# A change to a kernel

A Trainium2 kernel in raw Bass. Each change is traced through the code before it is run; then its result is given, and at the end why.

## The inputs

From the reference program:

~~~python
D_MODEL = 1024
BATCH = 1
SEQ = 512
DEPTH = 2
N_EVEN = (DEPTH + 1) // 2
N_ODD = DEPTH // 2
EPS = 1e-6
NEG_INF = -1e30
A_GROUPS = 4
A_GROUP_DIM = 128
A_CHUNK = 128
A_WIDTH = A_GROUPS * A_GROUP_DIM
B_HEADS = 8
B_KV_HEADS = 2
B_HEAD_DIM = 64
B_WIDTH = B_HEADS * B_HEAD_DIM
B_KV_WIDTH = B_KV_HEADS * B_HEAD_DIM
CMP_BLOCK = 32
CMP_STRIDE = 16
CMP_HIDDEN = 128
SLC_BLOCK = 64
SLC_TOPK = 16
WINDOW = 512
Q_BLOCK = 128
N_BRANCH = 3
MIX_WIDTH = A_WIDTH + B_WIDTH
EVEN_IN = 2 * A_WIDTH + B_WIDTH + 6 * B_KV_WIDTH + N_BRANCH * B_HEADS
EVEN_SPLITS = [int(c) for c in np.cumsum([A_WIDTH, A_WIDTH, B_WIDTH] + [B_KV_WIDTH] * 6)]
C_HEADS = 8
C_HEAD_DIM = 128
C_WIDTH = C_HEADS * C_HEAD_DIM
C_CHUNK = 64
ODD_IN = 4 * C_WIDTH
P_HEADS = 8
P_QDIM = 256
P_NKEYS = 128
P_TOPK = 16
P_EXPERTS = P_NKEYS * P_NKEYS
P_TOK_BLOCK = 128
kernel_name = "hybrid_gmlp_nsa_hgrn2_peer"
_drawn_inputs = setup_inputs
def setup_inputs(seed: int = 0) -> dict:
    key = jax.random.key(seed)
    ks = jax.random.split(key, 24)
    nrm = lambda k, shape, sc: jax.random.normal(k, shape, jnp.float32) * sc
    gain = lambda k, shape: 1.0 + 0.02 * jax.random.normal(k, shape, jnp.float32)
    return {
        "x": nrm(ks[0], (BATCH, SEQ, D_MODEL), 1.0),
        "norm_mix": gain(ks[1], (DEPTH, D_MODEL)),
        "norm_ffn": gain(ks[2], (DEPTH, D_MODEL)),
        "final_norm": gain(ks[3], (D_MODEL,)),
        "even_w_in": nrm(ks[4], (N_EVEN, D_MODEL, EVEN_IN), D_MODEL ** -0.5),
        "gmlp_ln_w": gain(ks[5], (N_EVEN, A_WIDTH)),
        "gmlp_w_s": nrm(ks[6], (N_EVEN, A_GROUPS, A_CHUNK, A_CHUNK), A_CHUNK ** -0.5),
        "gmlp_b_s": gain(ks[7], (N_EVEN, A_GROUPS, A_CHUNK)),
        "nsa_cmp_pos": nrm(ks[8], (N_EVEN, CMP_BLOCK, B_HEAD_DIM), 0.1),
        "nsa_ck_w1": nrm(ks[9], (N_EVEN, CMP_BLOCK * B_HEAD_DIM, CMP_HIDDEN), (CMP_BLOCK * B_HEAD_DIM) ** -0.5),
        "nsa_ck_w2": nrm(ks[10], (N_EVEN, CMP_HIDDEN, B_HEAD_DIM), CMP_HIDDEN ** -0.5),
        "nsa_cv_w1": nrm(ks[11], (N_EVEN, CMP_BLOCK * B_HEAD_DIM, CMP_HIDDEN), (CMP_BLOCK * B_HEAD_DIM) ** -0.5),
        "nsa_cv_w2": nrm(ks[12], (N_EVEN, CMP_HIDDEN, B_HEAD_DIM), CMP_HIDDEN ** -0.5),
        "even_w_out": nrm(ks[13], (N_EVEN, MIX_WIDTH, D_MODEL), MIX_WIDTH ** -0.5),
        "odd_w_in": nrm(ks[14], (N_ODD, D_MODEL, ODD_IN), D_MODEL ** -0.5),
        "hgrn_lower_bounds": nrm(ks[15], (DEPTH, C_WIDTH), 0.1),
        "hgrn_norm_w": gain(ks[16], (N_ODD, C_WIDTH)),
        "odd_w_out": nrm(ks[17], (N_ODD, C_WIDTH, D_MODEL), C_WIDTH ** -0.5),
        "peer_w_q": nrm(ks[18], (DEPTH, D_MODEL, P_HEADS * P_QDIM), D_MODEL ** -0.5),
        "peer_keys": nrm(ks[19], (DEPTH, P_HEADS, 2, P_NKEYS, P_QDIM // 2), (P_QDIM // 2) ** -0.5),
        "peer_u": nrm(ks[20], (DEPTH, P_EXPERTS, D_MODEL), D_MODEL ** -0.5),
        "peer_v": nrm(ks[21], (DEPTH, P_EXPERTS, D_MODEL), P_HEADS ** -0.5),
    }
def setup_inputs(seed=0):
    import zlib
    import numpy as np
    out = dict(_drawn_inputs(seed))
    spreads = {}
    factors = {'final_norm': 3.001, 'gmlp_ln_w': 2.728, 'hgrn_lower_bounds': 4.699, 'hgrn_norm_w': 3.397}
    for name, (base, spread) in spreads.items():
        noise = np.random.default_rng([zlib.crc32(name.encode()), seed]).standard_normal(out[name].shape)
        drawn = base * np.exp(spread * noise) if base else spread * noise
        out[name] = __import__('jax').numpy.asarray(drawn.astype(out[name].dtype))
    for name, factor in factors.items():
        out[name] = (out[name] * factor).astype(out[name].dtype)
    return out
~~~

## The kernel

This version passes the check below. Parts that the changes do not touch are left out, as marked.

~~~python
import concourse.bass as bass
from concourse import mybir
from contextlib import ExitStack
D_MODEL = 1024
SEQ = 512
DEPTH = 2
P = 128
TB = SEQ // P
KC = D_MODEL // P
EPS = 1e-6
NEG = -1e30
A_GROUPS = 4
B_HEADS = 8
HD = 64
CMP_BLOCK = 32
CMP_STRIDE = 16
N_CMP = (SEQ - CMP_BLOCK) // CMP_STRIDE + 1
# ... lines 18 to 20 left out
C_HEADS = 8
LEVELS = 7
P_HEADS = 8
TOPK = 16
NKEYS = 128
ROW = 2 * D_MODEL
NBUF = 8
GRP = 4
class Event:
    def __init__(self, sem, prime=2):
        self.sem, self.prime = sem, prime
# ... lines 32 to 35 left out
        self.eng, self.sem, self.n = eng, sem, 0
# ... lines 37 to 43 left out
def build(nc, x, wcol_mix, w_ffn, w_fin, w_even, ln_w, ws_t, b_s, pos, ck1, ck2, cv1, cv2, w_out_e,
# ... lines 45 to 50 left out
    AXX = mybir.AxisListType.X
    ds = bass.ds
    with ExitStack() as ctx:
        def sb(name, shape, dt=fp32):
            return ctx.enter_context(nc.sbuf_tensor(name, shape, dt))
# ... lines 56 to 58 left out
        def event(name, prime=2):
            e = Event(sem(name), prime)
            events.append(e)
            return e
        RA = sb("region_a", [P, KC * W_EVEN])
        RG = sb("region_g", [P, NBUF * ROW])
        RH = sb("region_h", [P, KC * SEQ])
        RC = sb("region_c", [P, 5632])
        X = sb("x_res", [P, TB + 1, D_MODEL])
        ident_z = sb("ident_z", [P, 2 * P])
        ident = ident_z[:, 0:P]
# ... lines 70 to 77 left out
        PS = ctx.enter_context(nc.psum_tensor("ps", [P, 8, 512], fp32))
        def carve(region, at, *shape):
            n = 1
            for s in shape:
                n *= s
            v = region[:, at:at + n]
            if len(shape) == 2:
                v = v.rearrange("p (a b) -> p a b", a=shape[0])
            if len(shape) == 3:
                v = v.rearrange("p (a b c) -> p a b c", a=shape[0], b=shape[1])
            return v
# ... lines 89 to 99 left out
        hT = carve(RH, 0, KC, SEQ)
        We = carve(RA, 0, KC, W_EVEN)
        tg = taker(RG)
        w_out_sb = tg(KC, D_MODEL)
# ... lines 104 to 106 left out
        vcd = tg(2, SEQ)
        tc = taker(RC)
        xnS = tc(2, D_MODEL)
        kT = tc(2, SEQ)
        vsw = tc(TB, 2, P)
        gates = tc(TB, 24)
        gu = tc(SEQ)
        gv = tc(SEQ)
        kvc = X[:, TB, :].rearrange("p (a b) -> p a b", a=2)
        alibi_c = tc(TB, N_CMP)
        valid_c = tc(TB, N_CMP)
        bs_sb = sb("bs_sb", [P, A_GROUPS])
        mean = sb("mean", [P, 4])
        w2s = sb("w2s", [P, 2, HD])
        pos_sb = sb("pos_sb", [P, CMP_BLOCK // 2])
        posb = sb("posb", [P, 2])
        hid = sb("hid", [P, 2, 2 * N_CMP])
        kcmp = sb("kcmp", [P, N_CMP])
# ... lines 125 to 144 stand in the diff
        wo_odd = carve(RG, 0, KC, D_MODEL)
        og = taker(RG, 8192 + KC * SEQ)
        qs, kk, bb, fg, gs, iS, sigm, ob = (og(SEQ) for _ in range(8))
        oc2 = taker(RC)
        dE = oc2(2, SEQ)
        qE = oc2(2, SEQ)
        kE = oc2(2, SEQ)
        attn = oc2(SEQ)
        kdT = oc2(SEQ)
        qd = oc2(SEQ)
        kd = oc2(SEQ)
        eb = oc2(SEQ)
        Sst = sb("state", [P, TB - 1, P])
        hgw = X[:, TB, :]
        lb = sb("lb", [P, 2, 8])
        lbst = sb("lbst", [P, 2, 2])
        lbraw = sb("lbraw", [P, 2, 8])
        wq = carve(RA, 0, KC, 2 * D_MODEL)
# ... lines 163 to 199 left out
        x_in, we_in, small_in, w1_in, wout_in = (sem(n) for n in ("x_in", "we_in", "small_in", "w1_in", "wout_in"))
        dup_in = sem("dup_in")
        wq_in, ffn_in, lb_in = sem("wq_in"), sem("ffn_in"), sem("lb_in")
        slab_in = [sem("slab_in0"), sem("slab_in1")]
        fin_in, stored = sem("fin_in"), [sem("stored0"), sem("stored1")]
        ss_ready, rs_ready = event("ss_ready"), event("rs_ready")
        xn_ready, xT_done, hT_ready = event("xn_ready"), event("xT_done"), event("hT_ready")
        fm_done, fm_out = event("fm_done"), event("fm_out")
        tm_done, uv_out, vsw_out = event("tm_done"), event("uv_out"), event("vsw_out")
        ln_ss, ln_rs, ln_done = event("ln_ss"), event("ln_rs"), event("ln_done")
        mix_done, a_ready, aT_done, aT_out = event("mix_done"), event("a_ready"), event("aT_done"), event("aT_out")
        posb_done, posb_out, hid_done, hid_out, cmp_done, cmp_out = (
            event(n) for n in ("posb_done", "posb_out", "hid_done", "hid_out", "cmp_done", "cmp_out"))
        q_staged, gate_sig = event("q_staged"), event("gate_sig")
        sc_done, z_ready, ec_ready, pc_ready, p_ready, pT_done, pT_out, pv_done, o_ready = (
# ... lines 215 to 220 stand in the diff
            event(n) for n in ("sig_ready", "fg_ready", "lf_ready", "dd_ready", "e_ready", "qe_ready",
                               "ke_ready", "lv_out"))
        lv_done = event("lv_done", 4)
        og_final = event("og_final")
        i_out, kds_ready, ebe_ready, kd_ready, kdT_done, kdT_out, kv_done, s_ready, oi_done, osq_ready = (
            event(n) for n in ("i_out", "kds_ready", "ebe_ready", "kd_ready", "kdT_done", "kdT_out", "kv_done",
                               "s_ready", "oi_done", "osq_ready"))
        oss_ready, ors_ready, og_ready, ogT_done, ogT_out = (
            event(n) for n in ("oss_ready", "ors_ready", "og_ready", "ogT_done", "ogT_out"))
        qk_ready = event("qk_ready")
        pxn_ready, pxT_done, pxT_out = event("pxn_ready"), event("pxT_done"), event("pxT_out")
        rq_done, rq_out, rqT_done, rqT_out, rs_done, rs_out = (
            event(n) for n in ("rq_done", "rq_out", "rqT_done", "rqT_out", "rs_done", "rs_out"))
        routed, gexp_in, gexp_out = event("routed"), event("gexp_in"), event("gexp_out")
        dots_ready, gelu_ready, w_ready, diag_ready = (
            event(n) for n in ("dots_ready", "gelu_ready", "w_ready", "diag_ready"))
        slot_done = event("slot_done", NBUF)
# ... lines 238 to 240 left out
        def after(eng, ev, n):
            v = ev.at(n)
            if isinstance(v, int):
                eng.wait_ge(ev.sem, v)
            else:
                r = eng.to_reg(v)
                eng.wait_ge(primed, 1)
                eng.wait_ge(ev.sem, r)
        def reached(eng, s, v):
            if isinstance(v, int):
                eng.wait_ge(s, v)
            else:
                r = eng.to_reg(v)
                eng.wait_ge(primed, 1)
                eng.wait_ge(s, r)
        def bc(ap, n):
            shape = list(ap.shape)
            return ap.unsqueeze(len(shape)).broadcast_to(shape + [n])
# ... lines 259 to 262 left out
        UNITS = 8
        def unit(i):
            return i // 2, i % 2
        LAYER_SLOTS = TB * P_HEADS * TOPK
        LAYER_UNITS = TB * P_HEADS
        @block.sync
        def _(sp):
            for e in events:
                sp.sem_inc(e.sem, e.prime)
            sp.sem_inc(primed, 1)
            sp.dma_start(X[:, 0:TB, :], x.rearrange("(b p) d -> p b d", p=P)).then_inc(x_in, 16)
# ... lines 274 to 276 left out
            sp.dma_start(ws_sb, ws_t).then_inc(small_in, 16)
            sp.dma_start(pos_sb[:], pos).then_inc(small_in, 16)
            sp.dma_start(w2s[:, 0, :], ck2).then_inc(small_in, 16)
            sp.dma_start(w2s[:, 1, :], cv2).then_inc(small_in, 16)
# ... lines 281 to 287 stand in the diff
                    src = kvc[g * HD:(g + 1) * HD, kv, :]
# ... lines 289 to 296 stand in the diff
            sp.dma_start(wrow, w_ffn[0:1, :].partition_broadcast(P)).then_inc(ffn_in, 16)
            after(sp, acc_out, TB - 1)
            sp.dma_start(hgw, hg_w.partition_broadcast(P)).then_inc(lb_in, 16)
            sp.dma_start(slab[:, 0, :], w_odd[0]).then_inc(slab_in[0], 16)
            sp.dma_start(slab[:, 1, :], w_odd[1]).then_inc(slab_in[1], 16)
            sp.dma_start(wq, w_q[1]).then_inc(wq_in, 16)
            sp.dma_start(keysT, keys[1]).then_inc(wq_in, 16)
            with sp.Fori(0, C_HEADS // 2 - 1) as hp:
                for e in range(2):
                    after(sp, pr_done, hp * 2 + e)
                    sp.dma_start(slab[:, e, :], w_odd[ds(hp * 2 + (e + 2), 1)].rearrange("o p n -> (o p) n")
                                 ).then_inc(slab_in[e], 16)
            after(sp, pr_done, C_HEADS - 1)
            sp.dma_start(wo_odd, w_out_o).then_inc(wout_in, 16)
# ... lines 311 to 320 left out
        def _(pool):
# ... lines 322 to 328 left out
            pool.sem_inc(half_set, 1)
# ... lines 330 to 359 left out
            pool.sem_inc(consts, 1)
# ... lines 361 to 365 left out
            pool.sem_inc(rs_ready.sem, 1)
            for tb in range(TB):
                after(pool, ln_ss, tb)
                inverse_root(mean[:], rstd[:, 4:8], 4, P)
                pool.sem_inc(ln_rs.sem, 1)
            def peer(layer):
                after(pool, ss_ready, 1 + 2 * layer)
                inverse_root(stat[:, 0:TB], rstd[:, 0:TB], TB, D_MODEL)
                pool.sem_inc(rs_ready.sem, 1)
# ... lines 375 to 388 left out
            pool.sem_inc(rs_ready.sem, 1)
            link.reset()
            with pool.Fori(0, C_HEADS) as h:
                for lev in range(LEVELS):
# ... lines 393 to 397 left out
                    k_ = kk.rearrange(left, h=2, l=n)[:, :, 0, :]
                    e_ = dE[:, lev % 2, :].rearrange(left, h=2, l=n)[:, :, 0, :]
                    g.tensor_tensor(o_, k_, e_, ALU.mult).then_inc(ke_ready.sem, 1)
                after(pool, oss_ready, h)
                inverse_root(mean[:], rstd[:, 4:8], 4, P)
                pool.sem_inc(ors_ready.sem, 1)
# ... lines 404 to 407 left out
            pool.sem_inc(rs_ready.sem, 1)
        @block.scalar
        def _(act):
# ... lines 411 to 414 left out
            for ch in range(8):
                after(act, fm_done, ch)
                dst = qT[:, ch, :] if ch < 4 else (kvc[:, ch - 4, :] if ch < 6 else kT[:, ch - 6, :])
                a.activation(dst, PS[:, 6 + ch % 2, :], ACT.Copy).then_inc(fm_out.sem, 1)
            for tb in range(TB):
# ... lines 420 to 425 left out
                a.activation(gates[:, tb, :], PS[:, 3 * (tb % 2) + 2, 256:280], ACT.Copy).then_inc(vsw_out.sem, 1)
                after(act, aT_done, tb)
                a.activation(mixT[:, 0:4, tb * P:(tb + 1) * P], v3(PS[:, 7, :], 4), ACT.Copy).then_inc(aT_out.sem, 1)
            after(act, vsw_out, TB - 1)
            link(a.activation(gates.rearrange("p a b -> p (a b)"), gates.rearrange("p a b -> p (a b)"), ACT.Sigmoid))
            act.sem_inc(gate_sig.sem, 1)
            after(act, posb_done, 0)
            link(a.activation(posb[:], PS[:, 0, 0:2], ACT.Copy))
            after(act, hid_done, 0)
            for kv in range(2):
                i = a.activation(hid[:, kv, :], PS[:, 1, kv * 64:kv * 64 + 2 * N_CMP], ACT.Gelu_apprx_tanh,
                                 bias=posb[:, kv:kv + 1])
            i.then_inc(hid_out.sem, 1)
            after(act, cmp_done, 0)
            a.activation(kcmp[:], PS[:, 2, 0:N_CMP], ACT.Copy)
            a.activation(vcmp[:], PS[0:N_CMP, 3, 0:2 * HD], ACT.Copy).then_inc(cmp_out.sem, 1)
            with act.Fori(0, 4) as c:
# ... lines 443 to 467 stand in the diff
                        exps(i + 1)
                after(act, oT_done, c)
                a.activation(mixT[:, ds(c + 4, 1), :].rearrange("p a b -> p (a b)"), PS[:, 4, :],
                             ACT.Copy).then_inc(oT_out.sem, 1)
            def peer(layer):
                U0, R0, S0, B0 = layer * LAYER_UNITS, layer * (LAYER_UNITS + 1), layer * LAYER_SLOTS, layer * (TB + 1)
                G0 = S0 // GRP
                def route(r):
                    after(act, rq_done, r)
                    a.activation(q_sb, v3(PS[:, 4, 0:256], 2), ACT.Copy).then_inc(rq_out.sem, 1)
                    after(act, rqT_done, r)
                    a.activation(qT_sb, v3(PS[:, 5, 0:256], 2), ACT.Copy).then_inc(rqT_out.sem, 1)
                def soft(r):
                    after(act, gexp_in, r)
                    a.activation(gexp, best, ACT.Exp, bias=gstat[:, 0:1],
                                 accum_out=gstat[:, 1:2]).then_inc(gexp_out.sem, 1)
                def diags(e, grp_index, slot_index, grp):
                    after(act, w_ready, grp_index)
                    for k in range(grp * GRP, grp * GRP + GRP):
                        after(act, slot_done, slot_index + (k - NBUF))
                        a.activation(diag[:, k % NBUF, :], ident, ACT.Copy,
                                     scale=wts[:, e * TOPK + k:e * TOPK + k + 1]).then_inc(diag_ready.sem, 1)
                after(act, pxT_done, B0)
                for j in range(2):
                    i = a.activation(hTb[:, 4 * j:4 * j + 4, :], v3(PS[:, 2 + j, :], 4), ACT.Copy)
                i.then_inc(pxT_out.sem, 1)
                route(R0)
                soft(R0)
                def pair(b, u, last):
                    for e in range(2):
                        if last and e == 1:
                            after(act, pxT_done, b + (B0 + 1))
                            after(act, rq_done, u + (R0 + 1))
                            for j in range(2):
                                i = a.activation(hTb[:, 4 * j:4 * j + 4, :], v3(PS[:, 2 + j, :], 4), ACT.Copy)
                            i.then_inc(pxT_out.sem, 1)
                        route(u + (e + 1 + R0))
                        for grp in range(TOPK // GRP):
                            gi = u * (TOPK // GRP) + (e * (TOPK // GRP) + grp + G0)
                            after(act, dots_ready, gi)
                            q0 = e * TOPK + grp * GRP
# ... lines 509 to 515 stand in the diff
                    pair(b, b * P_HEADS + (P_HEADS - 2), True)
            peer(0)
            link.reset()
            link(a.activation(lb[:, 0, :], lb[:, 1, :], ACT.Sigmoid))
            act.sem_inc(lf_ready.sem, 1)
            with act.Fori(0, C_HEADS // 2) as hp:
                for e in range(2):
                    h = hp * 2 + e
                    after(act, pr_done, h)
                    after(act, og_ready, h - 1)
# ... lines 526 to 528 left out
                    a.activation(v3(iS, 4), gi[:, :, 0:P], ACT.Copy).then_inc(i_out.sem, 1)
                    a.activation(v3(dE[:, 1, :], 4), gi[:, :, P:2 * P], ACT.Sigmoid).then_inc(sig_ready.sem, 1)
                    after(act, fg_ready, h)
                    a.activation(bb, fg, ACT.Ln).then_inc(lf_ready.sem, 1)
                    for lev in range(LEVELS):
                        after(act, dd_ready, h * LEVELS + lev)
                        a.activation(dE[:, lev % 2, :], dE[:, lev % 2, :], ACT.Exp).then_inc(e_ready.sem, 1)
                    after(act, kds_ready, h)
# ... lines 537 to 543 stand in the diff
                    a.activation(mixT[:, ds(h, 1), :].rearrange("p a b -> p (a b)"), PS[:, 7, :],
                                 ACT.Copy).then_inc(ogT_out.sem, 1)
            peer(1)
        @block.vector
        def _(dve):
# ... lines 549 to 552 left out
            link(v.memset(slope[:, 0:1], 4.0))
            link(v.memset(slope[:, 1:2], 0.25))
            link(v.tensor_tensor(lb[:, 1, :], lbraw[:, 1, :], lbraw[:, 0, :], ALU.subtract))
            dve.wait_ge(x_in, 16)
            def squares(n):
                for tb in range(TB):
                    link(v.tensor_tensor_reduce(out=xnS[:, tb % 2, :], in0=X[:, tb, :], in1=X[:, tb, :], scale=1.0,
                                                scalar=0.0, op0=ALU.mult, op1=ALU.add, accum_out=stat[:, tb:tb + 1]))
                dve.sem_inc(ss_ready.sem, 1)
            def normed_transposed(layer):
                dve.wait_ge(half_set, 1)
                for tb in range(TB):
# ... lines 565 to 569 left out
                    v.tensor_tensor(hT[:, :, tb * P:(tb + 1) * P],
                                    PS[:, 0:2, :].rearrange("p a (b c) -> p (a b) c", b=4),
                                    bc(wcol[:, layer, :], P), ALU.mult).then_inc(hT_ready.sem, 1)
# ... lines 573 to 576 left out
            for tb in range(TB):
# ... lines 578 to 581 left out
                link(v.tensor_tensor(v3(gvn, 4), v3(gv, 4), bc(mean[:], P), ALU.subtract))
                link(v.tensor_tensor(gsq, gvn, gvn, ALU.mult))
                link(v.tensor_reduce(mean[:], v3(gsq, 4), AXX, ALU.add))
                dve.sem_inc(ln_ss.sem, 1)
                link(v.tensor_tensor(gvn, gvn, lnw, ALU.mult))
                after(dve, ln_rs, tb)
                v.tensor_tensor(v3(gvn, 4), v3(gvn, 4), bc(rstd[:, 4:8], P), ALU.mult).then_inc(ln_done.sem, 1)
                after(dve, mix_done, tb)
                for gr in range(A_GROUPS):
                    last = v.scalar_tensor_tensor(gsq[:, gr * P:(gr + 1) * P], PS[:, 6, gr * P:(gr + 1) * P],
                                                  bs_sb[:, gr:gr + 1], gu[:, gr * P:(gr + 1) * P], ALU.add, ALU.mult)
                last.then_inc(a_ready.sem, 1)
                after(dve, aT_done, tb)
            link.reset()
            after(dve, gate_sig, 0)
            gview = gates.rearrange("p b (e c r) -> p b e c r", e=2, c=4)
# ... lines 598 to 645 stand in the diff
                for tb in range(TB):
                    n = layer * TB + tb
                    after(dve, wo_done, n)
                    p = 2 * (tb % 2)
                    v.tensor_tensor(X[:, tb, :].rearrange("p (a b) -> p a b", a=2),
                                    X[:, tb, :].rearrange("p (a b) -> p a b", a=2), PS[:, p:p + 2, :], ALU.add
# ... lines 652 to 654 left out
            def peer(layer):
                U0, R0, S0, B0 = layer * LAYER_UNITS, layer * (LAYER_UNITS + 1), layer * LAYER_SLOTS, layer * (TB + 1)
# ... lines 657 to 661 left out
                def prologue(b):
# ... lines 663 to 665 left out
                    dve.sem_inc(pxn_ready.sem, 1)
# ... lines 667 to 672 left out
                def scores_in(r):
                    after(dve, rs_done, r)
                    link(v.tensor_copy(s1, v3(PS[:, 6, 0:256], 2)))
                    dve.sem_inc(rs_out.sem, 1)
                    top16(vtop[:, 0, :], itop[:, 0, :], s1[:, 0, :], s2[:, 0, :])
                def second_half():
                    top16(vtop[:, 1, :], itop[:, 1, :], s1[:, 1, :], s2[:, 1, :])
                    link(v.tensor_copy(itopf, itop))
                def candidates(r):
# ... lines 682 to 684 left out
                    dve.sem_inc(gexp_in.sem, 1)
# ... lines 686 to 696 left out
                def gates_of(e, r):
# ... lines 698 to 700 left out
                    dve.sem_inc(routed.sem, 1)
                link(v.tensor_copy(rsb[:], rstd[:, 0:1]))
                link(v.scalar_tensor_tensor(XN2, X[:, 0, :], rsb[:], wrow, ALU.mult, ALU.mult))
                dve.sem_inc(pxn_ready.sem, 1)
# ... lines 705 to 710 left out
                def pair(b, u, last):
                    for e in range(2):
# ... lines 713 to 715 left out
                        for grp in range(TOPK // GRP):
                            gi = u * (TOPK // GRP) + (e * (TOPK // GRP) + grp + G0)
                            for k in range(grp * GRP, grp * GRP + GRP):
                                buf = k % NBUF
                                rounds = TOPK // NBUF
                                reached(dve, gathered[buf],
                                        u * (16 * rounds) + 16 * (rounds * (U0 + e) + k // NBUF + 1))
                                q = e * TOPK + k
                                i = v.tensor_tensor_reduce(out=gath[:, buf, 0:D_MODEL], in0=gath[:, buf, 0:D_MODEL],
                                                           in1=XN, scale=1.0, scalar=0.0, op0=ALU.mult, op1=ALU.add,
                                                           accum_out=dots[:, q:q + 1])
                            link(i)
                            dve.sem_inc(dots_ready.sem, 1)
                            after(dve, gelu_ready, gi)
                            q0 = e * TOPK + grp * GRP
                            v.tensor_tensor(wts[:, q0:q0 + GRP], gact[:, q0:q0 + GRP],
# ... lines 732 to 742 stand in the diff
                with dve.Fori(0, TB) as b:
                    link(v.tensor_copy(XN, XN2))
                    link.reset()
                    with dve.Fori(0, P_HEADS // 2 - 1) as hp:
                        pair(b, b * P_HEADS + hp * 2, False)
                    pair(b, b * P_HEADS + (P_HEADS - 2), True)
                    after(dve, acc_done, b + layer * TB)
                    xb = X[:, ds(b, 1), :].rearrange("p a (c d) -> p (a c) d", c=2)
                    link(v.tensor_tensor(xb, xb, PS[:, 0:2, :], ALU.add))
                    dve.sem_inc(acc_out.sem, 1)
# ... lines 753 to 766 left out
            with dve.Fori(0, C_HEADS // 2) as hp:
                for e in range(2):
# ... lines 769 to 775 left out
                    dve.sem_inc(fg_ready.sem, 1)
# ... lines 777 to 780 left out
                    dve.sem_inc(qk_ready.sem, 1)
# ... lines 782 to 784 left out
                    def distance(lev):
# ... lines 786 to 793 left out
                        v.tensor_tensor(d_[:, :, 1, :], b_[:, :, 1, :], ref, ALU.subtract).then_inc(dd_ready.sem, 1)
                    def evacuate(lev):
# ... lines 796 to 798 left out
                        dve.sem_inc(lv_out.sem, 1)
                    distance(0)
                    for lev in range(LEVELS):
                        n = 1 << lev
                        if lev + 1 < LEVELS:
                            distance(lev + 1)
                        after(dve, e_ready, h * LEVELS + lev)
                        if lev >= 2:
                            after(dve, lv_done, h * (LEVELS + 1) + (lev - 2))
                        v.tensor_tensor(qE[:, lev % 2, :].rearrange(halves, h=2, l=n)[:, :, 1, :],
                                        qs.rearrange(halves, h=2, l=n)[:, :, 1, :],
                                        dE[:, lev % 2, :].rearrange(halves, h=2, l=n)[:, :, 1, :], ALU.mult
                                        ).then_inc(qe_ready.sem, 1)
                        if lev:
                            evacuate(lev - 1)
                    link(v.tensor_tensor(v3(kd, 4), bc(v3(bb, 4)[:, :, P - 1], P), v3(bb, 4), ALU.subtract))
                    dve.sem_inc(kds_ready.sem, 1)
                    evacuate(LEVELS - 1)
                    evacuate(LEVELS)
                    after(dve, ebe_ready, h)
                    link(v.tensor_tensor(kd, kk, kd, ALU.mult))
# ... lines 820 to 829 stand in the diff
                    dve.sem_inc(oss_ready.sem, 1)
                    link(v.tensor_tensor(v3(ob, 4), v3(PS[:, 6, :], 4), v3(gs, 4), ALU.mult))
                    after(dve, ors_ready, h)
                    v.tensor_tensor(v3(ob, 4), v3(ob, 4), bc(rstd[:, 4:8], P), ALU.mult).then_inc(og_ready.sem, 1)
# ... lines 834 to 840 left out
            for b in range(TB):
# ... lines 842 to 844 left out
                v.scalar_tensor_tensor(dst, X[:, b, :], rstd[:, b:b + 1], wfin, ALU.mult, ALU.mult
                                       ).then_inc(og_final.sem, 1)
        @block.tensor
        def _(pe):
# ... lines 849 to 895 left out
            pe.wait_ge(w1_in, 32)
# ... lines 897 to 905 left out
            for kv, src in ((0, kcd), (1, vcd)):
                for j in range(J):
                    sv = src[:, :, 2 * j:2 * j + CMP_STRIDE * (N_CMP - 1) + 1:CMP_STRIDE]
                    i = t.matmul(PS[:, 1, kv * 64:kv * 64 + 2 * N_CMP].rearrange("p (a b) -> p a b", a=2),
                                 w1[:, kv, j * P:(j + 1) * P], sv, start=j == 0, stop=j == J - 1)
            i.then_inc(hid_done.sem, 1)
            after(pe, hid_out, 0)
            for g_ in range(2):
                t.matmul(PS[g_ * HD:(g_ + 1) * HD, 2, 0:N_CMP], w2s[:, 0, :], hid[:, 0, g_ * N_CMP:(g_ + 1) * N_CMP],
                         start=True, stop=True)
                i = t.matmul(PS[0:N_CMP, 3, g_ * HD:(g_ + 1) * HD], hid[:, 1, g_ * N_CMP:(g_ + 1) * N_CMP],
                             w2s[:, 1, :], start=True, stop=True)
            i.then_inc(cmp_done.sem, 1)
            after(pe, cmp_out, 0)
            after(pe, aT_out, TB - 1)
            with pe.Fori(0, 4) as c:
                after(pe, q_staged, c)
# ... lines 923 to 958 stand in the diff
                    i = t.transpose(PS[:, 4, qb * P:(qb + 1) * P], ot[:, qb * P:(qb + 1) * P], ident)
                i.then_inc(oT_done.sem, 1)
            def project_out(layer, w):
                pe.wait_ge(wout_in, 16 * (layer + 1))
                for tb in range(TB):
                    n = layer * TB + tb
                    after(pe, wo_out, n - 2)
                    for j in range(2):
                        for c in range(KC):
                            i = t.matmul(PS[:, 2 * (tb % 2) + j, :], mixT[:, c, tb * P:(tb + 1) * P],
                                         w[:, c, j * 512:(j + 1) * 512], start=c == 0, stop=c == KC - 1)
                    i.then_inc(wo_done.sem, 1)
            after(pe, oT_out, 3)
            project_out(0, w_out_sb)
            def peer(layer):
                U0, R0, S0, B0 = layer * LAYER_UNITS, layer * (LAYER_UNITS + 1), layer * LAYER_SLOTS, layer * (TB + 1)
# ... lines 975 to 1018 left out
                route(R0, 0)
                with pe.Fori(0, TB) as b:
                    after(pe, acc_out, b + (layer * TB - 1))
                    zero_products(True, False)
                    with pe.Fori(0, P_HEADS // 2 - 1) as hp:
                        pair(b, b * P_HEADS + hp * 2, hp * 2, False)
                    pair(b, b * P_HEADS + (P_HEADS - 2), P_HEADS - 2, True)
                    zero_products(False, True).then_inc(acc_done.sem, 1)
            peer(0)
# ... lines 1028 to 1050 stand in the diff
                            after(pe, qe_ready, h * LEVELS + lev)
                            after(pe, ke_ready, h * LEVELS + lev)
                            q_, k_ = qE[:, lev % 2, :], kE[:, lev % 2, :]
                        else:
                            q_, k_ = qs, kk
                        for tb in range(TB):
# ... lines 1057 to 1072 stand in the diff
                        o = PS[:, 6, tb * P:(tb + 1) * P]
                        if tb:
                            t.matmul(o, qd[:, tb * P:(tb + 1) * P], Sst[:, tb - 1, :], start=True, stop=False)
# ... lines 1076 to 1086 stand in the diff
def kernel(**inputs):
    import numpy as np
    import concourse.bacc as bacc
    from concourse import mybir as mb
    from concourse.bass_utils import run_bass_kernel_spmd as run
# ... lines 1092 to 1142 left out
~~~

## The check

Each version is built for the chip and then run in the instruction-level simulator with its race detector on. The run must end, and the outputs must be finite and agree with the reference within bounds. A version can fail by a data race, a semaphore race, a deadlock, NaN or inf, wrong values, a read of memory that it has not written, or a refusal by the build. The simulator fills memory that was never written with NaN and refuses most reads of bytes that still belong to an earlier tile. The race detector takes semaphore waits and drains, with what follows from them, as order. Queue order serves between TensorE's matmuls and transposes, except in the row-tile case below; on another engine it does not order a compute instruction's write after an earlier compute instruction's read, whatever the distance. It also counts as data races, when nothing orders them, two engines on one PSUM bank and 32-partition quadrant, reads included; two matmuls from different row tiles of one tiling mode into one bank and quadrant; and two Pool instructions in which different Q7 cores both read or both write the same 16 partitions, the cores being counted from each operand's start partition. A wait on an engine's compute instruction covers its earlier compute instructions. Most reads of SBUF or PSUM bytes last written under another tensor's name are refused, padding included.

## Change 1, to the kernel above

~~~diff
--- before.py
+++ after.py
@@ -125,20 +125,21 @@
         vcmp = sb("vcmp", [N_CMP, 2 * HD])
         slope = sb("slope", [P, 2])
         gst = sb("gst", [P, TB, 2, 3])
-        zc = sb("zc", [P, 2, N_CMP])
-        pc = sb("pc", [P, 2, N_CMP])
-        nmax = sb("nmax", [P, 2, 3])
-        sums = sb("sums", [P, 2, 3])
-        coef = sb("coef", [P, 3])
-        pcT = sb("pcT", [N_CMP, 2, P])
+        nmax = sb("nmax", [P, 2, 2])
+        sums = sb("sums", [P, 2, 2])
+        coef = sb("coef", [P, 2])
+        cmax = sb("cmax", [P, 2, TB])
+        csum = sb("csum", [P, 2, TB])
         ws_sb = carve(RG, 8192 + 4 * SEQ, 4, P)
         lnw = carve(RG, 8192 + 5 * SEQ, SEQ)
         gsq = carve(RG, 8192 + 6 * SEQ, SEQ)
         gvn = carve(RG, 8192 + 7 * SEQ, SEQ)
-        w1 = carve(RH, 0, 2, CMP_BLOCK // 2 * P)
+        w1 = carve(RG, 0, 2, CMP_BLOCK // 2 * P)
         zs = carve(RH, 0, 2, 2 * SEQ)
         ps_ = carve(RH, 4 * SEQ, 2, 2 * SEQ)
         pTs = carve(RC, 0, 2, 2 * SEQ)
+        pcT = X[0:N_CMP, TB, :].rearrange("p (a b c) -> p a b c", a=2, b=TB)
+        pc = carve(RG, 8192 + KC * SEQ + 4 * SEQ, 2, TB, N_CMP)
         qst = gu
         ot = gv
         slab = carve(RG, 0, 2, KC * 512)
@@ -215,6 +216,7 @@
             event(n) for n in ("sc_done", "z_ready", "ec_ready", "pc_ready", "p_ready", "pT_done", "pT_out",
                                "pv_done", "o_ready"))
         oT_done, oT_out = event("oT_done"), event("oT_out")
+        cs_done, pcT_done, pcT_out = event("cs_done"), event("pcT_done"), event("pcT_out")
         wo_done, wo_out = event("wo_done"), event("wo_out")
         pr_done = event("pr_done")
         sig_ready, fg_ready, lf_ready, dd_ready, e_ready, qe_ready, ke_ready, lv_out = (
@@ -281,7 +283,8 @@
             sp.dma_start(lbraw[:], lbs).then_inc(small_in, 16)
             sp.dma_start(We[:, :, TM_ALL:W_EVEN], w_even[:, :, TM_ALL:W_EVEN]).then_inc(we_in, 16)
             sp.dma_start(We[:, :, 0:TM_ALL], w_even[:, :, 0:TM_ALL]).then_inc(we_in, 16)
-            sp.dma_start(w_out_sb, w_out_e).then_inc(wout_in, 16)
+            sp.dma_start(w1[:, 0, :], ck1).then_inc(w1_in, 16)
+            sp.dma_start(w1[:, 1, :], cv1).then_inc(w1_in, 16)
             after(sp, fm_out, 7)
             for kv, dst in ((0, kcd), (1, vcd)):
                 for g in range(2):
@@ -289,8 +292,8 @@
                     sp.dma_start(dst[0:HD, g, :], src).then_inc(dup_in, 16)
                     sp.dma_start(dst[HD:P, g, 0:SEQ - 1], src[:, 1:SEQ]).then_inc(dup_in, 16)
             after(sp, tm_done, TB - 1)
-            sp.dma_start(w1[:, 0, :], ck1).then_inc(w1_in, 16)
-            sp.dma_start(w1[:, 1, :], cv1).then_inc(w1_in, 16)
+            after(sp, hid_done, 0)
+            sp.dma_start(w_out_sb, w_out_e).then_inc(wout_in, 16)
             sp.dma_start(wq, w_q[0]).then_inc(wq_in, 16)
             sp.dma_start(keysT, keys[0]).then_inc(wq_in, 16)
             after(sp, wo_out, TB - 1)
@@ -443,25 +446,28 @@
                 after(act, sc_done, c * UNITS - 1)
                 i = a.activation(qst, qT[:, ds(c, 1), :].rearrange("p a b -> p (a b)"), ACT.Copy)
                 i.then_inc(q_staged.sem, 1)
+                after(act, z_ready, c * (UNITS + 1))
+                a.activation(pc.rearrange("p a b c -> p (a b c)"), pc.rearrange("p a b c -> p (a b c)"), ACT.Exp,
+                             scale=0.125).then_inc(ec_ready.sem, 1)
                 def exps(i):
                     qb, e = unit(i)
                     par, nk = i % 2, (qb + 1) * P
-                    after(act, z_ready, c * UNITS + i)
+                    after(act, z_ready, c * (UNITS + 1) + (i + 1))
                     after(act, pT_done, c * UNITS + (i - 2))
-                    a.activation(pc[:, par, :], zc[:, par, :], ACT.Exp, bias=nmax[:, par, 2:3],
-                                 scale=0.125).then_inc(ec_ready.sem, 1)
                     for br in range(2):
                         last = a.activation(ps_[:, par, br * SEQ:br * SEQ + nk], zs[:, par, br * SEQ:br * SEQ + nk],
                                             ACT.Exp, bias=nmax[:, par, br:br + 1], scale=0.125,
                                             accum_out=sums[:, par, br:br + 1])
                     last.then_inc(p_ready.sem, 1)
                 exps(0)
+                after(act, pcT_done, c)
+                a.activation(pcT[:, :, :, :].rearrange("p a b c -> p a (b c)"),
+                             PS[0:N_CMP, 6:8, :], ACT.Copy).then_inc(pcT_out.sem, 1)
                 for i in range(UNITS):
                     qb, e = unit(i)
                     par, nk = i % 2, (qb + 1) * P
                     after(act, pT_done, c * UNITS + i)
                     after(act, pv_done, c * UNITS + (i - 2))
-                    a.activation(pcT[:, par, :], PS[0:N_CMP, 6 + par, 256:384], ACT.Copy)
                     a.activation(pTs[:, par, :].rearrange("p (a b) -> p a b", a=2)[:, :, 0:nk], PS[:, 4:6, 0:nk],
                                  ACT.Copy).then_inc(pT_out.sem, 1)
                     if i + 1 < UNITS:
@@ -509,7 +515,8 @@
                             a.activation(gact[:, q0:q0 + GRP], dots[:, q0:q0 + GRP], ACT.Gelu_apprx_tanh
                                          ).then_inc(gelu_ready.sem, 1)
                             diags(e, gi, u * TOPK + (e * TOPK + S0), grp)
-                        soft(u + (e + 1 + R0))
+                            if grp == 1:
+                                soft(u + (e + 1 + R0))
                 with act.Fori(0, TB) as b:
                     with act.Fori(0, P_HEADS // 2 - 1) as hp:
                         pair(b, b * P_HEADS + hp * 2, False)
@@ -537,7 +544,7 @@
                     a.activation(eb, bb, ACT.Exp)
                     a.activation(kd, kd, ACT.Exp).then_inc(ebe_ready.sem, 1)
                     after(act, kdT_done, h)
-                    a.activation(kdT, PS[:, 0, :], ACT.Copy).then_inc(kdT_out.sem, 1)
+                    a.activation(kdT, PS[:, 6, :], ACT.Copy).then_inc(kdT_out.sem, 1)
                     after(act, oi_done, h)
                     a.activation(v3(sigm, 4), v3(PS[:, 6, :], 4), ACT.Square).then_inc(osq_ready.sem, 1)
                     after(act, ogT_done, h)
@@ -598,48 +605,56 @@
             with dve.Fori(0, 4) as c:
                 for e in range(2):
                     link(v.tensor_copy(gst[:, :, e, :], gates[:, :, ds(c * 3 + 12 * e, 3)]))
+                after(dve, cs_done, c)
+                for e in range(2):
+                    link(v.scalar_tensor_tensor(pc[:, e, :, :], alibi_c, slope[:, e:e + 1],
+                                                PS[:, 5, e * P:e * P + TB * N_CMP].rearrange("p (a b) -> p a b", a=TB),
+                                                ALU.mult, ALU.add))
+                pc3 = pc.rearrange("p a b c -> p (a b) c")
+                cm, cs = cmax[:].rearrange("p a b -> p (a b)"), csum[:].rearrange("p a b -> p (a b)")
+                link(v.tensor_reduce(cm, pc3, AXX, ALU.max))
+                link(v.tensor_tensor(pc3, pc3, bc(cm, N_CMP), ALU.subtract))
+                dve.sem_inc(z_ready.sem, 1)
                 def biased(i):
                     qb, e = unit(i)
                     par, nk = i % 2, (qb + 1) * P
                     after(dve, sc_done, c * UNITS + i)
                     after(dve, p_ready, c * UNITS + (i - 2))
                     z = zs[:, par, :].rearrange("p (a b) -> p a b", a=2)[:, :, 0:nk]
-                    v.scalar_tensor_tensor(zc[:, par, :], alibi_c[:, qb, :], slope[:, e:e + 1],
-                                           PS[:, 6 + par, 192:192 + N_CMP], ALU.mult, ALU.add)
                     link(v.scalar_tensor_tensor(z, bmid(alibi[:, SEQ - nk:SEQ], 2), slope[:, e:e + 1],
                                                 PS[:, 2 * par:2 * par + 2, 0:nk], ALU.mult, ALU.add))
-                    v.tensor_reduce(nmax[:, par, 2:3], zc[:, par, :], AXX, ALU.max)
-                    link(v.tensor_reduce(nmax[:, par, 0:2], z, AXX, ALU.max))
+                    link(v.tensor_reduce(nmax[:, par, :], z, AXX, ALU.max))
                     link(v.tensor_scalar(nmax[:, par, :], nmax[:, par, :], -0.125, None, ALU.mult))
                     dve.sem_inc(z_ready.sem, 1)
                 def combine(i):
                     qb, e = unit(i)
                     par = i % 2
+                    after(dve, p_ready, c * UNITS + i)
+                    link(v.reciprocal(coef[:], sums[:, par, :]))
+                    link(v.tensor_tensor(coef[:], coef[:], gst[:, qb, e, 1:3], ALU.mult))
                     after(dve, pv_done, c * UNITS + i)
-                    link(v.tensor_scalar(coef[:], sums[:, par, :], 1e-30, None, ALU.max))
-                    link(v.reciprocal(coef[:], coef[:]))
-                    link(v.tensor_tensor(coef[:, 0:2], coef[:, 0:2], gst[:, qb, e, 1:3], ALU.mult))
-                    link(v.tensor_tensor(coef[:, 2:3], coef[:, 2:3], gst[:, qb, e, 0:1], ALU.mult))
                     o = v3(ot, 4)[:, qb, e * HD:(e + 1) * HD]
                     pv = PS[:, 6 + par, 0:192].rearrange("p (a b) -> p a b", a=3)
                     link(v.tensor_scalar(o, pv[:, 0, :], coef[:, 0:1], None, ALU.mult))
                     link(v.scalar_tensor_tensor(o, pv[:, 1, :], coef[:, 1:2], o, ALU.mult, ALU.add))
-                    link(v.scalar_tensor_tensor(o, pv[:, 2, :], coef[:, 2:3], o, ALU.mult, ALU.add))
+                    link(v.scalar_tensor_tensor(o, pv[:, 2, :], csum[:, e, qb:qb + 1], o, ALU.mult, ALU.add))
                     dve.sem_inc(o_ready.sem, 1)
                 after(dve, oT_done, c - 1)
                 biased(0)
+                after(dve, ec_ready, c)
+                vb = valid_c.rearrange("p b n -> p (b n)")
+                for e in range(2):
+                    pe_ = pc[:, e, :, :].rearrange("p b n -> p (b n)")
+                    link(v.tensor_tensor(pe_, pe_, vb, ALU.mult))
+                dve.sem_inc(pc_ready.sem, 1)
+                link(v.tensor_reduce(cs, pc3, AXX, ALU.add))
+                link(v.tensor_scalar(cs, cs, 1e-30, None, ALU.max))
+                link(v.reciprocal(cs, cs))
+                link(v.tensor_tensor(csum[:], csum[:], gst[:, :, :, 0].rearrange("p b e -> p e b"), ALU.mult))
                 for i in range(UNITS):
-                    qb, e = unit(i)
-                    par = i % 2
-                    after(dve, ec_ready, c * UNITS + i)
-                    v.tensor_tensor_reduce(out=pc[:, par, :], in0=pc[:, par, :], in1=valid_c[:, qb, :], scale=1.0,
-                                           scalar=0.0, op0=ALU.mult, op1=ALU.add, accum_out=sums[:, par, 2:3]
-                                           ).then_inc(pc_ready.sem, 1)
-                    if i:
-                        combine(i - 1)
                     if i + 1 < UNITS:
                         biased(i + 1)
-                combine(UNITS - 1)
+                    combine(i)
                 link(v.tensor_scalar(slope[:], slope[:], 0.5, None, ALU.mult))
                 link.reset()
             def residual(layer):
@@ -732,11 +747,9 @@
                                             gate[:, e, grp * GRP:grp * GRP + GRP], ALU.mult).then_inc(w_ready.sem, 1)
                             if grp == 0:
                                 scores_in(r)
+                                second_half()
                             if grp == 1:
-                                second_half()
-                            if grp == 2:
                                 candidates(r)
-                            if grp == 3:
                                 chosen(1 - e)
                                 gates_of(1 - e, r)
                         link.reset()
@@ -820,10 +833,10 @@
                     link(v.tensor_tensor(qd, qs, eb, ALU.mult))
                     dve.sem_inc(kd_ready.sem, 1)
                     after(dve, kv_done, h)
-                    link(v.tensor_copy(Sst[:, 0, :], PS[:, 1, 0:P]))
+                    link(v.tensor_copy(Sst[:, 0, :], PS[:, 7, 0:P]))
                     for b in (1, 2):
                         link(v.scalar_tensor_tensor(Sst[:, b, :], Sst[:, b - 1, :], v3(eb, 4)[:, b, P - 1:P],
-                                                    PS[:, 1, b * P:(b + 1) * P], ALU.mult, ALU.add))
+                                                    PS[:, 7, b * P:(b + 1) * P], ALU.mult, ALU.add))
                     dve.sem_inc(s_ready.sem, 1)
                     after(dve, osq_ready, h)
                     link(v.tensor_reduce(mean[:], v3(sigm, 4), AXX, ALU.add))
@@ -923,36 +936,48 @@
                 def scores(i):
                     qb, e = unit(i)
                     par, nk = i % 2, (qb + 1) * P
-                    after(pe, z_ready, c * UNITS + (i - 2))
-                    after(pe, o_ready, c * UNITS + (i - 2))
+                    after(pe, z_ready, c * (UNITS + 1) + (i - 1) if i >= 2 else c * (UNITS + 1) + (i - 2))
                     r = slice(e * HD, (e + 1) * HD)
                     for br in range(2):
-                        t.matmul(PS[:, 2 * par + br, 0:nk], qst[r, qb * P:(qb + 1) * P], kT[r, br, 0:nk],
-                                 start=True, stop=True)
-                    t.matmul(PS[:, 6 + par, 192:192 + N_CMP], qst[r, qb * P:(qb + 1) * P], kcmp[r, :],
-                             start=True, stop=True).then_inc(sc_done.sem, 1)
+                        k_ = t.matmul(PS[:, 2 * par + br, 0:nk], qst[r, qb * P:(qb + 1) * P], kT[r, br, 0:nk],
+                                      start=True, stop=True)
+                    k_.then_inc(sc_done.sem, 1)
                 after(pe, oT_out, c - 1)
+                after(pe, o_ready, c * UNITS - 1)
+                for i in range(UNITS):
+                    qb, e = unit(i)
+                    r = slice(e * HD, (e + 1) * HD)
+                    k_ = t.matmul(PS[:, 5, e * P + qb * N_CMP:e * P + (qb + 1) * N_CMP], qst[r, qb * P:(qb + 1) * P],
+                                  kcmp[r, :], start=True, stop=True)
+                k_.then_inc(cs_done.sem, 1)
                 scores(0)
+                scores(1)
+                after(pe, pc_ready, c)
+                for i in range(UNITS):
+                    qb, e = unit(i)
+                    k_ = t.transpose(PS[0:N_CMP, 6 + e, qb * P:(qb + 1) * P], pc[:, e, qb, :], ident)
+                k_.then_inc(pcT_done.sem, 1)
+                after(pe, pcT_out, c)
                 for i in range(UNITS):
                     qb, e = unit(i)
                     par = i % 2
-                    if i + 1 < UNITS:
+                    if 1 <= i < UNITS - 1:
                         scores(i + 1)
                     after(pe, p_ready, c * UNITS + i)
-                    after(pe, pc_ready, c * UNITS + i)
                     after(pe, pT_out, c * UNITS + (i - 1))
                     for br in range(2):
                         for kt in range(qb + 1):
-                            t.transpose(PS[:, 4 + br, kt * P:(kt + 1) * P],
-                                        ps_[:, par, br * SEQ + kt * P:br * SEQ + (kt + 1) * P], ident)
-                    t.transpose(PS[0:N_CMP, 6 + par, 256:384], pc[:, par, :], ident).then_inc(pT_done.sem, 1)
+                            k_ = t.transpose(PS[:, 4 + br, kt * P:(kt + 1) * P],
+                                             ps_[:, par, br * SEQ + kt * P:br * SEQ + (kt + 1) * P], ident)
+                    k_.then_inc(pT_done.sem, 1)
                     after(pe, pT_out, c * UNITS + i)
+                    after(pe, o_ready, c * UNITS + (i - 2))
                     for br in range(2):
                         for kt in range(qb + 1):
                             t.matmul(PS[:, 6 + par, br * HD:(br + 1) * HD],
                                      pTs[:, par, br * SEQ + kt * P:br * SEQ + (kt + 1) * P],
                                      vsw[:, kt, br, e * HD:(e + 1) * HD], start=kt == 0, stop=kt == qb)
-                    t.matmul(PS[:, 6 + par, 2 * HD:3 * HD], pcT[:, par, :], vcmp[:, e * HD:(e + 1) * HD],
+                    t.matmul(PS[:, 6 + par, 2 * HD:3 * HD], pcT[:, e, qb, :], vcmp[:, e * HD:(e + 1) * HD],
                              start=True, stop=True).then_inc(pv_done.sem, 1)
                 after(pe, o_ready, c * UNITS + (UNITS - 1))
                 for qb in range(TB):
@@ -1028,23 +1053,37 @@
             after(pe, acc_out, TB - 1)
             transposes(1)
             after(pe, hT_ready, 2 * TB - 1)
-            with pe.Fori(0, C_HEADS // 2) as hp:
+            def projections(W, part, parts):
+                todo = [(j, None, c) for c in range(KC) for j in range(2)]
+                todo += [(None, tb, c) for tb in range(TB) for c in range(KC)]
+                cost = [2 if tb is None else 1 for _, tb, _ in todo]
+                last, done = None, 0
+                for (j, tb, c), w_ in zip(todo, cost):
+                    mine = done * parts // sum(cost) == part
+                    done += w_
+                    if not mine:
+                        continue
+                    if tb is None:
+                        last = t.matmul(PS[:, j, :], W[:, c, j * P:(j + 1) * P], hT[:, c, :],
+                                        start=c == 0, stop=c == KC - 1)
+                    else:
+                        last = t.matmul(PS[:, 2 + tb // 2, (tb % 2) * 256:(tb % 2 + 1) * 256],
+                                        hT[:, c, tb * P:(tb + 1) * P], W[:, c, 256:512],
+                                        start=c == 0, stop=c == KC - 1)
+                if part == parts - 1:
+                    last.then_inc(pr_done.sem, 1)
+            SHARES = LEVELS + 1 + 4
+            def head_pair(hp, final):
                 for e in range(2):
                     h = hp * 2 + e
-                    W = slab[:, e, :].rearrange("p (c n) -> p c n", c=KC)
-                    reached(pe, slab_in[e], hp * 16 + 16)
-                    after(pe, s_ready, h - 1)
-                    after(pe, og_ready, h - 1)
-                    for j in range(2):
-                        for c in range(KC):
-                            t.matmul(PS[:, j, :], W[:, c, j * P:(j + 1) * P], hT[:, c, :],
-                                     start=c == 0, stop=c == KC - 1)
-                    for tb in range(TB):
-                        for c in range(KC):
-                            i = t.matmul(PS[:, 2 + tb // 2, (tb % 2) * 256:(tb % 2 + 1) * 256],
-                                         hT[:, c, tb * P:(tb + 1) * P], W[:, c, 256:512],
-                                         start=c == 0, stop=c == KC - 1)
-                    i.then_inc(pr_done.sem, 1)
+                    W = slab[:, 1 - e, :].rearrange("p (c n) -> p c n", c=KC)
+                    more = not (final and e == 1)
+                    def share(n):
+                        if more:
+                            projections(W, n, SHARES)
+                    if more:
+                        reached(pe, slab_in[1 - e], hp * 16 + 16 * (1 + e))
+                        after(pe, qk_ready, h)
                     for lev in range(LEVELS + 1):
                         after(pe, lv_out, h * (LEVELS + 1) + (lev - 2))
                         if lev < LEVELS:
@@ -1057,16 +1096,20 @@
                             i = t.matmul(PS[:, 4 + lev % 2, tb * P:(tb + 1) * P], k_[:, tb * P:(tb + 1) * P],
                                          q_[:, tb * P:(tb + 1) * P], start=True, stop=True)
                         i.then_inc(lv_done.sem, 1)
+                        share(lev)
                     after(pe, kd_ready, h)
+                    after(pe, og_ready, h - 1)
                     for tb in range(TB):
-                        i = t.transpose(PS[:, 0, tb * P:(tb + 1) * P], kd[:, tb * P:(tb + 1) * P], ident)
+                        i = t.transpose(PS[:, 6, tb * P:(tb + 1) * P], kd[:, tb * P:(tb + 1) * P], ident)
                     i.then_inc(kdT_done.sem, 1)
+                    share(LEVELS + 1)
                     after(pe, kdT_out, h)
-                    after(pe, i_out, h)
+                    after(pe, ogT_out, h - 1)
                     for tb in range(TB):
-                        i = t.matmul(PS[:, 1, tb * P:(tb + 1) * P], kdT[:, tb * P:(tb + 1) * P],
+                        i = t.matmul(PS[:, 7, tb * P:(tb + 1) * P], kdT[:, tb * P:(tb + 1) * P],
                                      iS[:, tb * P:(tb + 1) * P], start=True, stop=True)
                     i.then_inc(kv_done.sem, 1)
+                    share(LEVELS + 2)
                     after(pe, s_ready, h)
                     after(pe, lv_out, h * (LEVELS + 1) + LEVELS)
                     for tb in range(TB):
@@ -1076,11 +1119,17 @@
                         i = t.matmul(o, attn[:, tb * P:(tb + 1) * P], iS[:, tb * P:(tb + 1) * P],
                                      start=tb == 0, stop=True)
                     i.then_inc(oi_done.sem, 1)
+                    share(LEVELS + 3)
+                    share(LEVELS + 4)
                     after(pe, og_ready, h)
-                    after(pe, ogT_out, h - 1)
                     for tb in range(TB):
                         i = t.transpose(PS[:, 7, tb * P:(tb + 1) * P], ob[:, tb * P:(tb + 1) * P], ident)
                     i.then_inc(ogT_done.sem, 1)
+            reached(pe, slab_in[0], 16)
+            projections(slab[:, 0, :].rearrange("p (c n) -> p c n", c=KC), 0, 1)
+            with pe.Fori(0, C_HEADS // 2 - 1) as hp:
+                head_pair(hp, False)
+            head_pair(C_HEADS // 2 - 1, True)
             after(pe, ogT_out, C_HEADS - 1)
             project_out(1, wo_odd)
             peer(1)
~~~

### Trace

1. The hunks, in order.
   - Allocations: `zc` goes; `nmax`, `sums` and `coef` shrink to two columns; `cmax` and `csum` are new. `w1` moves from RH to RG offset 0, `pcT` to `X[0:N_CMP, TB, :]`, `pc` to RG at 8192+4096+2048 = 14336.
   - Events: `cs_done`, `pcT_done`, `pcT_out`.
   - Sync: `w1` loads early; `w_out_sb` loads after `hid_done`.
   - ACT attention: one Exp over all of `pc`, `z_ready` indexed by 9 per `c`, one `pcT` copy from banks 6 and 7.
   - ACT `soft` moves to `grp == 1`; ACT `kdT` reads bank 6.
   - DVE attention: the compressed branch is batched from bank 5, and `combine` follows `biased(i + 1)`.
   - DVE peer: routing work moves to groups 0 and 1. DVE state reads bank 7.
   - PE attention: compressed scores for all eight units go to bank 5, and their transposes to banks 6 and 7.
   - PE odd layer: next-head projections are spread through the head; `kdT` uses bank 6 and kv bank 7.

2. Does `w1` collide with `w_out_sb` in RG? `w1` is 2·16·128 = 4096 columns at 0..4095, inside `w_out_sb` at 0..8191. The sync queue now has `after(sp, hid_done, 0)` before `sp.dma_start(w_out_sb, w_out_e)`. `hid_done` sits on the last hid matmul, so every earlier TensorE read of `w1` is covered. `pe.wait_ge(w1_in, 32)` covers both loads. `project_out` still waits `wout_in`. Closed.

3. Can that sync wait hang? `hid_done` needs `w1_in` and the duplicated k/v, whose DMAs are issued earlier on the same queue. The later `wq` and `keysT` loads are needed only by the peer layer. No cycle shows.

4. Who else uses `pcT` and `pc` bytes? `pcT` overlays `kvc`, which the duplication DMAs read. The hid matmuls use `kcd` and `vcd`, filled by those DMAs, so PE work after hid is behind them, and ACT writes `pcT` only after `pcT_done`. `hgw` reuses the row only after `acc_out`. `pc` spans 14336..14583. The carve lines of that part of RG are left out; by size this fits the start of `kcd`, dead after hid, and the first `pc` write waits `cs_done`, later on PE. Nothing printed contradicts it.

5. `z_ready` counts. DVE posts 9 per `c`: one for `pc`, then units 0..7 at indices 1..8. ACT waits `c*9` for `pc` and `c*9 + i + 1` for unit i. PE `scores(2)` waits `c*9 + 1`, unit 0; `scores(7)` waits `c*9 + 6`, unit 5. For c=1, `scores(0)` waits 7 (unit 6 of c=0) and `scores(1)` waits 8 (unit 7). Each is the last reader of the banks to be overwritten. Consistent.

6. The compressed scores on PE:
   `k_ = t.matmul(PS[:, 5, e * P + qb * N_CMP:e * P + (qb + 1) * N_CMP], qst[r, qb * P:(qb + 1) * P], kcmp[r, :], start=True, stop=True)` with `r = slice(e * HD, (e + 1) * HD)`.
   Columns: N_CMP = 31. Unit 0 (qb 0, e 0) writes 0..30; unit 1 (qb 0, e 1) writes 128..158; unit 2 writes 31..61; unit 7 writes 221..251. No columns overlap, and all stay below 512. Each `start` clears bits, not data, and nothing accumulates afterwards, so the values would be right.

7. Is queue order enough between these eight matmuls? `r` is partitions 0..63 for e=0 and 64..127 for e=1. Contraction is 64 rows and the output 128 partitions in both, so the tiling mode is the same, and the operands start at partition 0 or 64. The Trainium skill (TensorE page) takes the row tile from where the operands start in SBUF, so units 0, 2, 4, 6 sit in row tile 0 and units 1, 3, 5, 7 in row tile 64. All eight write `PS[:, 5, ...]` on all 128 partitions, hence all four quadrants of bank 5.

8. Is anything between unit 0 and unit 1? The loop body has no `after`; the only increment is `k_.then_inc(cs_done.sem, 1)` after unit 7. The Trainium skill (PSUM page) states that different row tiles may not access one PSUM bank at the same time and that software must synchronise them; measured, such writes raise the collision error, or at narrow widths give wrong sums. Disjoint columns do not help, since the conflict is by bank and quadrant. The check's queue-order allowance excludes exactly this case.

9. Did the old placement have the same pattern? Its compressed matmul wrote `PS[:, 6 + par, 192:192 + N_CMP]`, with `par = i % 2` equal to `e`: e=0 went to bank 6 and e=1 to bank 7. The branch scores still use `2 * par + br`, banks 0, 1 against 2, 3. So each row tile had its own banks, and `scores(0)` followed by `scores(1)` without a wait remains sound. Bank 5 is the new sharing. The conflict is in the code for c=0, units 0 and 1, and depends on no data.

10. The rest of attention. PE transposes fill all 512 columns of `PS[0:31, 6..7]` before `pcT_done`, so the ACT copy of [31, 2, 512] reads only written words. PE waits `pcT_out` before reusing those banks. `transpose` into bank 5 for unit 0 follows `p_ready`, behind DVE's read of bank 5. `combine(i)` needs `pv_done(i)`, which needs `o_ready(i - 2)`; no cycle.

11. Odd layer. Cost is 16·2 + 32·1 = 64 and there are 12 shares; the last item gives 63·12//64 = 11, so `pr_done` is posted once per head. Slab waits are 16(hp+1) for slab 1 and 16(hp+2) for slab 0, matching the reloads. Bank 2's tb 0 group ends before the tb 1 `start`. `og_ready` of h−1 guards bank 6, and `ogT_out` of h−1 guards bank 7. Whether `qk_ready` follows ACT's reads of banks 2 and 3 lies in lines left out, so it stays open.

12. Peer. DVE posts `w_ready` for group 1 before `candidates` posts `gexp_in`; ACT runs `diags` of group 1 and then `soft`, answering `gexp_out`. In printed lines this order closes without a cycle.

13. Weighing: step 8 is met first, in the even layer's attention, and holds on every schedule, because no semaphore separates adjacent matmuls of the two row tiles in bank 5. The remaining places close or rest on hidden lines. The forecast is a data race, reported between the e=0 and e=1 compressed-score matmuls.

Verdict before the run: it fails with a data race (chance of passing: 5 in 100).

### Result

The version failed with a data race.

~~~text
PsumBankConflict: PSUM bank conflict (core 0): PE WRITE(ps) and the earlier PE WRITE(ps) both use PSUM bank 5, partitions 0-31, and nothing orders them: the earlier instruction is PE instruction #293 and engine PE is only synchronized with PE instructions through #292. PSUM collision: two Tensor Engine matmuls from different row tiles (stationary operands at SBUF partitions 0 and 64, tiling mode 64x128) write the same PSUM bank quadrant (partitions 0-127 and 0-127) without ordering. The PE array runs different row tiles of one tiling mode concurrently; on trn2 this is NRT error 1004 (PSUM_COLLISION) at 4 or more fp32 columns per matmul and silently wrong sums at 1-2 columns.
Prior Instruction I-5209 :  PE Matmult wait:S[o_ready]>=R[PE_tmp_5205] out=[dt.float32@ps_set+2560:[[4096, 128], [1, 31]]] in=[dt.float32@kcmp_set:[[31, 64], [1, 31]], dt.float32@region_c_set+4192:[[5632, 64], [1, 128]]] start_tensor_calc=True stop_tensor_calc=True tile_size=(64, 128) tile_position=(0, 0) 
Current Instruction I-5210 :  PE Matmult out=[dt.float32@ps_set+2688:[[4096, 128], [1, 31]]] in=[dt.float32@kcmp_set+1984:[[31, 64], [1, 31]], dt.float32@region_c_set+364640:[[5632, 64], [1, 128]]] start_tensor_calc=True stop_tensor_calc=True tile_size=(64, 128) tile_position=(64, 0) 
~~~

## Trying a fix

Steps 6 to 8 found it: I-5209 (unit 0, `kcmp` partition 0) and I-5210 (unit 1, partition 64) write bank 5 at `ps` offsets 2560 and 2688 from different row tiles, mode 64x128. Each row tile needs its own bank; bank 4 is free there after `oT_out`.

~~~diff
--- before.py
+++ after.py
@@ -609,5 +609,5 @@
                 for e in range(2):
                     link(v.scalar_tensor_tensor(pc[:, e, :, :], alibi_c, slope[:, e:e + 1],
-                                                PS[:, 5, e * P:e * P + TB * N_CMP].rearrange("p (a b) -> p a b", a=TB),
+                                                PS[:, 4 + e, e * P:e * P + TB * N_CMP].rearrange("p (a b) -> p a b", a=TB),
                                                 ALU.mult, ALU.add))
                 pc3 = pc.rearrange("p a b c -> p (a b) c")
@@ -948,5 +948,5 @@
                     qb, e = unit(i)
                     r = slice(e * HD, (e + 1) * HD)
-                    k_ = t.matmul(PS[:, 5, e * P + qb * N_CMP:e * P + (qb + 1) * N_CMP], qst[r, qb * P:(qb + 1) * P],
+                    k_ = t.matmul(PS[:, 4 + e, e * P + qb * N_CMP:e * P + (qb + 1) * N_CMP], qst[r, qb * P:(qb + 1) * P],
                                   kcmp[r, :], start=True, stop=True)
                 k_.then_inc(cs_done.sem, 1)
~~~

Row tile 0 now writes only bank 4 and row tile 64 only bank 5, and DVE reads the matching banks. Before the writes, `oT_out` of c-1 frees bank 4 from ACT's copy; unit 0's transposes refill both banks only after `p_ready`, behind DVE's reads. No count or allocation changes. A second fault may hide in the odd layer, where `qk_ready` must cover reads of banks 2 and 3 in left-out lines, or in the peer reordering. Chance of passing: 85 in 100.

The patched version passed the check.

The run confirms that separate banks cure the fault; it was not made on a chip. "Row tile 0 now writes only bank 4" holds for this loop alone: the branch scores put row tile 0 in banks 0 and 1 and row tile 64 in banks 2 and 3. At c=0 the `oT_out` wait is primed, so bank 4's earlier users rest on left-out lines. "Each row tile needs its own bank" is stricter than the rule: a semaphore wait between the matmuls of the two row tiles would also have ordered them in one bank. The batching is kept, with no wait added.

## Why change 1 failed

The rule is the Trainium skill's (PSUM page): matmuls from different row tiles of one tiling mode need software order between them to write one PSUM bank and quadrant, disjoint columns or not. Before the change `6 + par`, with `par` equal to `e`, kept the two row tiles apart. A run on a chip would meet the fault too: that page measured error 1004 from 4 fp32 columns upward, and each matmul here writes 31.

The trace in hindsight. Steps 6 to 8 decided the case and hold, and step 9 correctly named the old protection by separate banks. Its words "without a wait" are inexact: `scores(1)` begins with a `z_ready` wait, but on index c*9 - 1, which is primed at c=0 and otherwise posted in the pass before, so it orders nothing between `scores(0)` and `scores(1)`; the conclusion stands on the separate banks. Step 4 placed `kcd` on left-out lines, and step 11 left `qk_ready` against ACT's reads of banks 2 and 3 open. The patched version changes neither place and passes, so the check raises no objection to them; that proves neither hunk alone. The trace named no second fault, and none showed.

To carry over. When matmuls of one tiling mode are batched into one PSUM bank, compare the start partitions of their SBUF operands: halves at 0 and 64 are different row tiles, so disjoint columns and TensorE queue order do not protect a shared bank and quadrant.
